# Four-layer trunk with gated feed-forward blocks, three mixer kinds and memory attention

A Trainium2 kernel in Tile, and a series of changes to it. Each change is traced through the code, then its result is given.

The kernel runs `DEPTH` = 4 layers, each a gated feed-forward block, a mixer of one of three kinds with attention over a memory, and a second feed-forward block, on 256 rows held as two 128-row tiles in `self.x`. Weight units stream by DMA on `nc.sync` into `raw` tiles, and `split` turns each one into a rounded `hi` part on ScalarE and a remainder `lo` on VectorE, held in a ring of `RING` = 10 slots per tag. `mm3`, `down` and `go` add three float32r products per operand pair into PSUM, which stands for one product close to float32. Normalisation and residual work is cut into stages that wait in `self.bg`, and each `slot` call issues the next waiting stage, if there is one, between matmuls and pumps the weight ring. Tile slots and data dependencies order the engines, and the whole body is issued inside `tc.manual_schedule()`.

## The inputs

The reference program's inputs, by name, type and shape:

~~~text
x: float32 [1, 256, 1024]
mem: float32 [1, 256, 1024]
positions: int32 [1, 256]
norm_g: float32 [4, 6, 1024]
mem_norm_g: float32 [4, 1024]
w_mem_kv: float32 [4, 1024, 512]
ffn_w_gate_up: float32 [4, 2, 1024, 5632]
ffn_w_down: float32 [4, 2, 2816, 1024]
a_w_in: float32 [2, 1024, 1792]
a_spatial_w: float32 [2, 12, 128, 128]
a_spatial_b: float32 [2, 12, 128]
a_v_norm_g: float32 [2, 768]
a_w_out: float32 [2, 1024, 1024]
b_w_in: float32 [1, 1024, 2560]
b_w_out: float32 [1, 512, 1024]
c_w_in: float32 [1, 1024, 2572]
c_forget_bias: float32 [1, 12]
c_w_out: float32 [1, 1024, 1024]
~~~

## The kernel

This version passes the check below.

~~~python
from collections import deque
from contextlib import ExitStack
import numpy as np
import concourse.bass as bass
import concourse.tile as tile
from concourse import mybir
from concourse._compat import with_exitstack
F32 = mybir.dt.float32
F32R = mybir.dt.float32r
I32 = mybir.dt.int32
BF16 = mybir.dt.bfloat16
AF = mybir.ActivationFunctionType
ALU = mybir.AluOpType
AX = mybir.AxisListType
P = 128
SEQ = 256
D = 1024
KD = D // P
DFF = 2816
NF = DFF // P
DEPTH = 4
NH = 12
HD = 64
MIX = NH * HD
MEMW = 256
EPS = 1e-6
LN_EPS = 1e-5
BIG = 1e30
RING = 10
RAW = 4
HELD = 8
GRP = 4
MIX_GROUPS = {
    0: [((768, 1280),), ((1280, 1536), (0, 256)), ((256, 768),)],
    1: [((0, 512),), ((512, 1024),), ((1024, 1536),), ((1536, 2048),), ((2048, 2304),)],
    2: [((1536, 2048),), ((2048, 2316),)],
}
MIX_COLS = {
    0: [1536, 1664],
    1: [2304, 2432],
    2: [128 * i for i in range(12)] + [2316, 2444],
}
N_OUT = {0: 8, 1: 4, 2: 8}
def ffn_chunks(l, f):
    order = [("g0", l, f, i) for i in range(4)] + [("u0", l, f, i) for i in range(4)]
    nd = 0
    for j in range(GRP, NF):
        order += [("G", l, f, j), ("U", l, f, j)]
        if j >= 7 and nd < NF - HELD:
            order.append(("D", l, f, nd))
            nd += 1
    while nd < NF:
        order.append(("D", l, f, nd))
        nd += 1
    return order
def group_units(width):
    per = 1024 // width
    k = 0
    while k < KD:
        n = min(per, KD - k)
        yield k, n
        k += n
def group_width(rng):
    return sum(b - a for a, b in rng)
def plan():
    order = []
    for l in range(DEPTH):
        kind = l % 3
        order += ffn_chunks(l, 0)
        order += [("M", l, i) for i in range(4)]
        for g, rng in enumerate(MIX_GROUPS[kind]):
            order += [("R", l, g, k, n) for k, n in group_units(group_width(rng))]
        order += [("C", l, c) for c in range(len(MIX_COLS[kind]))]
        order += [("O", l, j) for j in range(N_OUT[kind])]
        order += ffn_chunks(l, 1)
    return order
def unit_shape(key):
    if key[0] in ("g0", "u0", "M"):
        return 2, 512
    if key[0] == "R":
        return key[4], group_width(MIX_GROUPS[key[1] % 3][key[2]])
    if key[0] in ("G", "U", "C"):
        return 8, 128
    return 1, 1024
def pack_weights(i):
    w_in = {0: i["a_w_in"][0], 1: i["b_w_in"][0], 2: i["c_w_in"][0], 3: i["a_w_in"][1]}
    w_out = {0: i["a_w_out"][0], 1: i["b_w_out"][0], 2: i["c_w_out"][0], 3: i["a_w_out"][1]}
    def rows(w, k, n):
        return w[k * P:(k + n) * P].reshape(n, P, -1).transpose(1, 0, 2)
    parts = []
    for key in plan():
        c = key[0]
        l = key[1]
        if c in ("g0", "u0"):
            w = i["ffn_w_gate_up"][l, key[2]]
            o = 0 if c == "g0" else DFF
            a = rows(w[:, o:o + 512], 2 * key[3], 2)
        elif c in ("G", "U"):
            w = i["ffn_w_gate_up"][l, key[2]]
            o = (0 if c == "G" else DFF) + P * key[3]
            a = rows(w[:, o:o + P], 0, 8)
        elif c == "D":
            a = rows(i["ffn_w_down"][l, key[2]], key[3], 1)
        elif c == "M":
            a = rows(i["w_mem_kv"][l], 2 * key[2], 2)
        elif c == "R":
            w = np.concatenate([w_in[l][:, x:y] for x, y in MIX_GROUPS[l % 3][key[2]]], axis=1)
            a = rows(w, key[3], key[4])
        elif c == "C":
            o = MIX_COLS[l % 3][key[2]]
            a = rows(w_in[l][:, o:o + P], 0, 8)
        else:
            a = rows(w_out[l], key[2], 1)
        assert a.shape == (P,) + unit_shape(key), (key, a.shape)
        parts.append(a.reshape(-1))
    return np.concatenate(parts)
def constants():
    s = np.arange(P)[:, None]
    t = np.arange(P)[None, :]
    ident = np.eye(P, dtype=np.float32)
    tri1 = np.concatenate([(s <= t), np.ones((P, P), bool)], axis=1).astype(np.float32)
    q = np.arange(P)[:, None, None]
    k = np.arange(SEQ)[None, None, :]
    dist = q + P - k
    g = np.arange(3)[None, :, None]
    ok = np.where(g == 0, (dist >= 0) & (dist <= 128),
                  (dist >= 0) & (dist % np.where(g == 1, 4, 16) == 0))
    mask_b = np.where(ok, 0.0, BIG).astype(np.float32)
    mask_c = np.where(dist[:, 0] >= 0, 0.0, BIG).astype(np.float32)
    inv = (10000.0 ** (-np.arange(0, HD, 2, dtype=np.float64) / HD)).astype(np.float32)
    return {"ident": ident, "tri1": tri1, "mask_b": mask_b, "mask_c": mask_c, "inv_freq": inv.reshape(1, -1)}
class Trunk:
    def __init__(self, ctx, tc, io):
        self.ctx, self.tc, self.nc, self.io = ctx, tc, tc.nc, io
        pool = lambda name, bufs=1, **kw: ctx.enter_context(tc.tile_pool(name=name, bufs=bufs, **kw))
        self.const = pool("const")
        self.wp = pool("wp")
        self.main = pool("main")
        self.small = pool("small", 4)
        self.ps = pool("ps", space=bass.MemoryType.PSUM)
        self.dram = pool("dram", space=bass.MemoryType.DRAM)
        self.plan = plan()
        self.offs = []
        o = 0
        for key in self.plan:
            a, b = unit_shape(key)
            self.offs.append(o)
            o += P * a * b
        self.loaded = self.split_n = self.taken = self.released = 0
        self.raws = deque()
        self.ready = deque()
        self.bg = deque()
    def rot(self, *shape):
        t = self.ps.tile([P, 512], F32, tag="rot", name="rot", bufs=4)
        return t
    def acc(self):
        return self.ps.tile([P, 1024], F32, tag="acc", name="acc", bufs=2)
    def load_next(self):
        if self.loaded == len(self.plan):
            return
        a, b = unit_shape(self.plan[self.loaded])
        n = a * b
        o = self.offs[self.loaded]
        t = self.wp.tile([P, 1024], F32, tag="raw", name="raw", bufs=RAW)
        self.nc.sync.dma_start(out=t[:, :n], in_=self.io["w"][o:o + P * n].rearrange("(p n) -> p n", p=P))
        self.raws.append((t, n))
        self.loaded += 1
    def split_next(self):
        t, n = self.raws.popleft()
        hi = self.wp.tile([P, 1024], F32R, tag="hi", name="hi", bufs=RING)
        lo = self.wp.tile([P, 1024], F32R, tag="lo", name="lo", bufs=RING)
        self.split(hi[:, :n], lo[:, :n], t[:, :n])
        self.ready.append((hi, lo))
        self.split_n += 1
        self.load_next()
    def pump(self, lag=1, most=2):
        while most and self.split_n < len(self.plan) and self.split_n < self.released + RING - lag:
            self.split_next()
            most -= 1
    def split(self, hi, lo, src):
        self.nc.scalar.activation(out=hi, in_=src, func=AF.Copy)
        self.nc.vector.tensor_tensor(out=lo, in0=src, in1=hi.bitcast(F32), op=ALU.subtract)
    def take(self, *key):
        assert self.plan[self.taken] == key, (self.plan[self.taken], key)
        while not self.ready:
            self.split_next()
        a, b = unit_shape(key)
        self.taken += 1
        return tuple(t[:, :a * b].rearrange("p (a b) -> p a b", a=a) for t in self.ready.popleft())
    def slot(self, free=0):
        self.released += free
        if self.bg:
            self.bg.popleft()()
        self.pump()
    def flush(self, n=0):
        while len(self.bg) > n:
            self.bg.popleft()()
    def mm3(self, out, a, b, start, stop):
        mm = self.nc.tensor.matmul
        mm(out, a[0], b[0], start=start, stop=False)
        mm(out, a[0], b[1], start=False, stop=False)
        mm(out, a[1], b[0], start=False, stop=stop)
    def rows_chunk(self, out, x, k, t, w, kk, start, stop):
        lh = tuple(v[:, k, t * P:(t + 1) * P] for v in x)
        self.mm3(out, lh, tuple(v[:, kk, :] for v in w), start, stop)
    def cols_unit(self, out, x, w):
        for k in range(KD):
            self.mm3(out, tuple(v[:, k, :] for v in w), tuple(v[:, k, :] for v in x), k == 0, k == KD - 1)
    def rsqrt(self, out, ss, eps_tile):
        g = self.nc.gpsimd
        g.tensor_tensor(out=out, in0=ss, in1=eps_tile, op=ALU.add)
        g.tensor_tensor(out=out, in0=out, in1=self.neghalf, op=ALU.pow)
    def gain(self, l, n, tag):
        t = self.main.tile([P, D], F32, tag=tag, name=tag)
        self.nc.sync.dma_start(out=t, in_=self.io["norm_g"][l, n].partition_broadcast(P))
        return t
    def ln_stages(self, st, t, ps, post_scale, post_eps, gpost, gpre):
        nc = self.nc
        if "rows" not in st:
            st["rows"] = None
        junk = lambda: self.main.tile([P, D], BF16, tag="junk", name="junk")
        ss = self.small.tile([P, 1], F32, tag="ss", name="ss")
        r = self.small.tile([P, 1], F32, tag="r", name="r")
        ss2 = self.small.tile([P, 1], F32, tag="ss2", name="ss2")
        r2 = self.small.tile([P, 1], F32, tag="r2", name="r2")
        x = self.x[t]
        def rows():
            if st["rows"] is None:
                st["rows"] = self.main.tile([P, 2, D], F32, tag="rows", name="rows")
            return st["rows"][:, t, :]
        def s1():
            nc.scalar.activation(out=junk(), in_=ps, func=AF.Square, scale=post_scale, accum_out=ss)
            nc.vector.tensor_tensor(out=rows(), in0=ps, in1=gpost, op=ALU.mult)
            self.rsqrt(r, ss, post_eps)
        def s2():
            nc.vector.scalar_tensor_tensor(out=x, in0=rows(), scalar=r, in1=x, op0=ALU.mult, op1=ALU.add)
        def s3():
            nc.scalar.activation(out=junk(), in_=x, func=AF.Square, scale=1 / 32, accum_out=ss2)
            self.rsqrt(r2, ss2, self.eps1)
        def s4():
            nc.vector.scalar_tensor_tensor(out=rows(), in0=x, scalar=r2, in1=gpre, op0=ALU.mult, op1=ALU.mult)
        out = []
        if ps is not None:
            out += [s1, s2]
        if gpre is not None:
            out += [s3, s4]
        return out
    def transpose_rows(self, rows, xt, t, n=KD):
        nc = self.nc
        for k0 in range(0, n, 4):
            ps = self.rot()
            for k in range(k0, k0 + 4):
                nc.tensor.transpose(ps[:, (k - k0) * P:(k - k0 + 1) * P], rows[:, k * P:(k + 1) * P], self.ident)
            src = ps.rearrange("p (k t) -> p k t", k=4)
            self.split(xt[0][:, k0:k0 + 4, t * P:(t + 1) * P], xt[1][:, k0:k0 + 4, t * P:(t + 1) * P], src)
    def new_xt(self):
        return tuple(self.main.tile([P, KD, SEQ], F32R, tag=n, name=n) for n in ("xth", "xtl"))
    def boundary(self, ys, post, pre):
        st = {}
        gpost = None if post is None else post[0]
        scale, eps = (None, None) if post is None else post[1:]
        stages = [
            self.ln_stages(st, t, None if ys is None else ys[t], scale, eps, gpost, pre) for t in range(2)
        ]
        return st, stages
    def setup(self):
        nc, io, c = self.nc, self.io, self.const
        self.x = [c.tile([P, D], F32, name=f"x{t}") for t in range(2)]
        for t in range(2):
            nc.sync.dma_start(out=self.x[t], in_=io["x"][t * P:(t + 1) * P, :])
        self.gpre = self.gain(0, 0, "gpre")
        self.ident = c.tile([P, P], F32, name="ident")
        nc.sync.dma_start(out=self.ident, in_=io["ident"])
        for _ in range(RAW):
            self.load_next()
        self.neghalf = c.tile([P, 1], F32, name="neghalf")
        self.eps1 = c.tile([P, 1], F32, name="eps1")
        self.eps16 = c.tile([P, 1], F32, name="eps16")
        nc.gpsimd.memset(self.neghalf, -0.5)
        nc.gpsimd.memset(self.eps1, EPS)
        nc.gpsimd.memset(self.eps16, 16 * EPS)
        self.boundary_state = self.boundary(None, None, self.gpre)
        for t in range(2):
            for s in self.boundary_state[1][t]:
                s()
        self.pump(most=2)
    def setup2(self):
        nc, io, c = self.nc, self.io, self.const
        self.tri1 = c.tile([P, SEQ], F32, name="tri1")
        nc.sync.dma_start(out=self.tri1, in_=io["tri1"])
        self.mg = c.tile([P, DEPTH * KD], F32, name="mg")
        nc.sync.dma_start(out=self.mg, in_=io["mem_g"])
        self.R = c.tile([P, SEQ], F32, name="R")
        ones = self.tri1[:, P:2 * P]
        ps = self.rot()
        for k in range(KD):
            m = self.mem_chunk(k)
            sq = self.main.tile([P, SEQ], F32, tag="memf", name="memf", bufs=1)
            nc.scalar.activation(out=sq, in_=m, func=AF.Square, scale=1 / 32)
            nc.tensor.matmul(ps[:, :SEQ], ones, sq, start=(k == 0), stop=(k == KD - 1))
        nc.vector.tensor_scalar(out=self.R, in0=ps[:, :SEQ], scalar1=EPS, scalar2=None, op0=ALU.add)
        nc.gpsimd.tensor_tensor(out=self.R, in0=self.R, in1=self.neghalf.to_broadcast([P, SEQ]), op=ALU.pow)
    def rope_tables(self):
        nc, io, c = self.nc, self.io, self.const
        self.cos = c.tile([P, 2, HD], F32, name="cos")
        self.sin = c.tile([P, 2, HD], F32, name="sin")
        H = HD // 2
        with self.tc.tile_pool(name="rope", bufs=1) as rp:
            pi = rp.tile([P, 2], I32, name="pi")
            nc.sync.dma_start(out=pi, in_=io["pos"])
            inv = rp.tile([P, H], F32, name="inv")
            nc.sync.dma_start(out=inv, in_=io["inv_freq"][0].partition_broadcast(P))
            pf = rp.tile([P, 2], F32, name="pf")
            nc.vector.tensor_copy(out=pf, in_=pi)
            a = rp.tile([P, 2, H], F32, name="a")
            for t in range(2):
                nc.vector.tensor_scalar(out=a[:, t], in0=inv, scalar1=pf[:, t:t + 1], scalar2=None, op0=ALU.mult)
            parts = []
            rest = 2 * np.pi
            for bits in (8, 11, 11):
                e = np.floor(np.log2(rest)) + 1 - bits
                p = float(np.floor(rest * 2.0 ** -e) * 2.0 ** e)
                parts.append(p)
                rest -= p
            parts.append(float(np.float32(rest)))
            magic = 12582912.0
            kt = rp.tile([P, 2, H], F32, name="kt")
            def reduce(dst, src, unit, shift):
                nc.vector.tensor_scalar(out=kt, in0=src, scalar1=float(np.float32(1 / (2 * np.pi * unit))),
                                        scalar2=shift, op0=ALU.mult, op1=ALU.add)
                nc.vector.tensor_scalar(out=kt, in0=kt, scalar1=magic, scalar2=None, op0=ALU.add)
                nc.vector.tensor_scalar(out=kt, in0=kt, scalar1=magic, scalar2=None, op0=ALU.subtract)
                for p in parts:
                    nc.vector.scalar_tensor_tensor(out=dst, in0=kt, scalar=-p * unit, in1=src,
                                                   op0=ALU.mult, op1=ALU.add)
                    src = dst
            reduce(a, a, 4096.0, 0.0)
            for tab, shift in ((self.cos, 0.25), (self.sin, 0.0)):
                b = rp.tile([P, 2, H], F32, name="b", bufs=2)
                reduce(b, a, 1.0, shift)
                lim = 3.1415925
                if shift:
                    nc.vector.tensor_scalar(out=b, in0=b, scalar1=float(np.float32(np.pi / 2)), scalar2=None, op0=ALU.add)
                nc.vector.tensor_scalar(out=b, in0=b, scalar1=lim, scalar2=-lim, op0=ALU.min, op1=ALU.max)
                nc.scalar.activation(out=tab[:, :, H:], in_=b, func=AF.Sin)
                nc.vector.tensor_scalar(out=tab[:, :, :H], in0=tab[:, :, H:], scalar1=1.0 if shift else -1.0,
                                        scalar2=None, op0=ALU.mult)
    def mem_chunk(self, k):
        m = self.main.tile([P, SEQ], F32, tag="memraw", name="memraw", bufs=3)
        self.nc.sync.dma_start(out=m, in_=self.io["mem_t"][k * P:(k + 1) * P, :])
        return m
    def ffn(self, l, f, post_next, pre_next, last=False):
        nc, tc = self.nc, self.tc
        st, stages = self.boundary_state
        with tc.tile_pool(name=f"ffn{l}{f}", bufs=1) as fp:
            h0 = tuple(fp.tile([P, GRP, SEQ], F32R, name=n) for n in ("h0h", "h0l"))
            xt = self.new_xt()
            self.transpose_rows(st["rows"][:, 0, :], xt, 0)
            self.bg.extend(stages[1])
            held = [self.take("g0", l, f, i) for i in range(4)]
            hrow = [None, None]
            def group0(t):
                g = self.rot()
                for i in range(4):
                    for kk in range(2):
                        k = 2 * i + kk
                        self.rows_chunk(g, xt, k, t, held[i], kk, k == 0, k == 7)
                    self.slot(t)
                T = fp.tile([P, 512], F32, tag="T", name="T", bufs=2)
                hrow[t] = T
                nc.scalar.activation(out=T, in_=g, func=AF.Tanh, scale=0.5)
                nc.vector.scalar_tensor_tensor(out=T, in0=T, scalar=1.0, in1=g, op0=ALU.add, op1=ALU.mult)
                u = self.rot()
                if t == 0:
                    held.extend(self.take("u0", l, f, i) for i in range(4))
                for i in range(4):
                    for kk in range(2):
                        k = 2 * i + kk
                        self.rows_chunk(u, xt, k, t, held[4 + i], kk, k == 0, k == 7)
                    self.slot(t)
                nc.vector.tensor_tensor(out=T, in0=T, in1=u, op=ALU.mult)
            def group0_t(t):
                self.transpose_rows(hrow[t], h0, t, GRP)
            group0(0)
            self.flush()
            self.transpose_rows(st["rows"][:, 1, :], xt, 1)
            group0(1)
            group0_t(0)
            gpost = self.gain(l, post_next[0], "gpost")
            gpre = self.gain(*pre_next, "gpre") if pre_next else None
            hs = {}
            ys = [None, None]
            def hT(j, t):
                if j < GRP:
                    return tuple(h[:, j, t * P:(t + 1) * P] for h in h0)
                return tuple(h[:, t * P:(t + 1) * P] for h in hs[j])
            def down(j, t, w):
                a = hT(j, t)
                mm = nc.tensor.matmul
                for x, y in ((a[0], w[0]), (a[0], w[1]), (a[1], w[0])):
                    for n in range(2):
                        mm(ys[t][:, n * 512:(n + 1) * 512], x, y[:, 0, n * 512:(n + 1) * 512],
                           start=(j == 0 and x is a[0] and y is w[0]),
                           stop=(j == NF - 1 and x is a[1]))
            nd = 0
            for j in range(GRP, NF):
                ps = self.rot().rearrange("p (a b) -> p a b", a=2)
                self.cols_unit(ps[:, 0, :], xt, self.take("G", l, f, j))
                self.slot(1)
                self.cols_unit(ps[:, 1, :], xt, self.take("U", l, f, j))
                T = fp.tile([P, SEQ], F32, tag="t", name="t", bufs=3)
                nc.scalar.activation(out=T, in_=ps[:, 0, :], func=AF.Tanh, scale=0.5)
                nc.vector.scalar_tensor_tensor(out=T, in0=T, scalar=1.0, in1=ps[:, 0, :], op0=ALU.add, op1=ALU.mult)
                nc.vector.tensor_tensor(out=T, in0=T, in1=ps[:, 1, :], op=ALU.mult)
                hs[j] = tuple(fp.tile([P, SEQ], F32R, tag=n, name=n, bufs=10) for n in ("hh", "hl"))
                self.split(hs[j][0], hs[j][1], T)
                self.slot(1)
                if j == GRP:
                    group0_t(1)
                    ys = [self.acc() for _ in range(2)]
                if j >= 7 and nd < NF - HELD:
                    w = self.take("D", l, f, nd)
                    for t in range(2):
                        down(nd, t, w)
                    nd += 1
                    self.slot(1)
            held = [self.take("D", l, f, j) for j in range(nd, NF)]
            for j in range(nd, NF):
                down(j, 0, held[j - nd])
                self.slot()
            st, stages = self.boundary(ys, (gpost, 1 / 16, self.eps16), gpre)
            self.boundary_state = st, stages
            self.bg.extend(stages[0])
            for j in range(nd, NF):
                down(j, 1, held[j - nd])
                self.slot(1)
            self.flush()
        if last:
            for t in range(2):
                if t:
                    self.bg.extend(stages[1])
                    self.flush()
                nc.sync.dma_start(out=self.io["out"][t * P:(t + 1) * P, :], in_=self.x[t])
    def mem_kv(self, l):
        nc = self.nc
        stages = self.boundary_state[1]
        self.bg.extend(stages[1])
        km = self.main.tile([P, 2, SEQ], F32, tag="km", name="km")
        vm = self.main.tile([P, 2, SEQ], F32, tag="vm", name="vm")
        ps = [self.rot() for _ in range(4)]
        got = deque()
        def prep(k):
            m = self.mem_chunk(k)
            f = self.main.tile([P, SEQ], F32, tag="memf", name="memf", bufs=1)
            nc.vector.scalar_tensor_tensor(out=f, in0=m, scalar=self.mg[:, l * KD + k:l * KD + k + 1], in1=self.R,
                                           op0=ALU.mult, op1=ALU.mult)
            h = tuple(self.main.tile([P, SEQ], F32R, tag=n, name=n, bufs=3) for n in ("mh", "ml"))
            self.split(h[0], h[1], f)
            got.append(h)
        for k in range(3):
            prep(k)
        for i in range(4):
            w = self.take("M", l, i)
            for kk in range(2):
                k = 2 * i + kk
                m = got.popleft()
                for c in range(2):
                    self.mm3(ps[c][:, :SEQ], tuple(v[:, kk, c * P:(c + 1) * P] for v in w), m, k == 0, k == KD - 1)
                for t in range(2):
                    self.mm3(ps[2 + t][:, :SEQ], tuple(v[:, t * P:(t + 1) * P] for v in m),
                             tuple(v[:, kk, 256:512] for v in w), k == 0, k == KD - 1)
                if k + 3 < KD:
                    prep(k + 3)
                self.slot(kk)
        self.flush()
        for c in range(2):
            nc.scalar.activation(out=km[:, c, :], in_=ps[c][:, :SEQ], func=AF.Copy)
            nc.vector.tensor_copy(out=vm[:, c, :], in_=ps[2 + c][:, :SEQ])
        return km, vm
    def in_rows(self, l, g, xt):
        rng = MIX_GROUPS[l % 3][g]
        n = group_width(rng)
        ps = [self.rot() for _ in range(2)]
        for k, m in group_units(n):
            w = self.take("R", l, g, k, m)
            for t in range(2):
                for kk in range(m):
                    self.rows_chunk(ps[t][:, :n], xt, k + kk, t, w, kk, k + kk == 0, k + kk == KD - 1)
            self.slot(1)
        return ps
    def in_cols(self, l, c, xt, out):
        self.cols_unit(out, xt, self.take("C", l, c))
        self.slot(1)
    def q_mem(self, l, c0, xt):
        qm = self.main.tile([P, 2, SEQ], F32, tag="qm", name="qm")
        ps = self.rot().rearrange("p (a b) -> p a b", a=2)
        for c in range(2):
            self.in_cols(l, c0 + c, xt, ps[:, c, :])
        self.nc.scalar.activation(out=qm, in_=ps, func=AF.Copy, scale=-0.125)
        return qm
    def mem_steps(self, mp, qm, km, vm, o, y0, rows):
        nc = self.nc
        def step(t, pr):
            s = {}
            def S():
                s["s"] = self.rot().rearrange("p (a b) -> p a b", a=2)
                for e in range(2):
                    nc.tensor.matmul(s["s"][:, e, :], qm[pr * HD:(pr + 1) * HD, e, t * P:(t + 1) * P],
                                     km[pr * HD:(pr + 1) * HD, e, :], start=True, stop=True)
                mn = self.small.tile([P, 2], F32, tag="mn", name="mn")
                nc.vector.tensor_reduce(out=mn, in_=s["s"], axis=AX.X, op=ALU.min)
                if pr == 0:
                    self.mden[t] = self.small.tile([P, 4], F32, tag="mden", name="mden")
                p = s["p"] = mp.tile([P, 2, SEQ], F32, tag="mp", name="mp", bufs=2)
                for e in range(2):
                    nc.scalar.activation(out=p[:, e, :], in_=s["s"][:, e, :], func=AF.Exp, scale=-1.0,
                                         bias=mn[:, e:e + 1], accum_out=self.mden[t][:, 2 * e + pr:2 * e + pr + 1])
            def T():
                ps = self.rot()
                for b in range(4):
                    nc.tensor.transpose(ps[:, b * P:(b + 1) * P], s["p"][:, b // 2, (b % 2) * P:(b % 2 + 1) * P],
                                        self.ident)
                s["pt"] = mp.tile([P, 4, P], F32, tag="mpt", name="mpt", bufs=2)
                nc.vector.tensor_copy(out=s["pt"], in_=ps.rearrange("p (a b) -> p a b", a=4))
            def V():
                for e in range(2):
                    h = 2 * e + pr
                    for k in range(2):
                        nc.tensor.matmul(o[t][:, y0 + h * HD:y0 + (h + 1) * HD], s["pt"][:, 2 * e + k, :],
                                         vm[:, k, h * HD:(h + 1) * HD], start=(k == 0), stop=(k == 1))
            def F():
                if pr == 1:
                    rd = self.small.tile([P, 4], F32, tag="mrd", name="mrd")
                    nc.vector.reciprocal(out=rd, in_=self.mden[t])
                    nc.vector.tensor_tensor(
                        out=rows[:, t, y0:y0 + MEMW].rearrange("p (h d) -> p h d", h=4),
                        in0=o[t][:, y0:y0 + MEMW].rearrange("p (h d) -> p h d", h=4),
                        in1=rd.unsqueeze(2).to_broadcast([P, 4, HD]), op=ALU.mult)
            return S, T, V, F
        self.mden = [None, None]
        return [[step(t, pr) for pr in range(2)] for t in range(2)]
    def run_steps(self, steps, at=None):
        at = at or {}
        n = len(steps)
        for i in range(min(2, n)):
            steps[i][0]()
        for i in range(n):
            steps[i][1]()
            if i + 2 < n:
                steps[i + 2][0]()
            if i in at:
                at[i]()
            steps[i][2]()
            steps[i][3]()
            self.pump()
    def out_proj(self, l, rows, n, post, scale, eps, pre, mid):
        nc = self.nc
        yt = self.new_xt()
        self.transpose_rows(rows[:, 0, :], yt, 0, n)
        mid()
        held = [self.take("O", l, j) for j in range(n)]
        ys = [self.acc() for _ in range(2)]
        def go(t, j):
            w = held[j]
            a = tuple(v[:, j, t * P:(t + 1) * P] for v in yt)
            for x, y in ((a[0], w[0]), (a[0], w[1]), (a[1], w[0])):
                for h in range(2):
                    nc.tensor.matmul(ys[t][:, h * 512:(h + 1) * 512], x, y[:, 0, h * 512:(h + 1) * 512],
                                     start=(j == 0 and x is a[0] and y is w[0]),
                                     stop=(j == n - 1 and x is a[1]))
        for j in range(n):
            go(0, j)
            self.slot()
        self.transpose_rows(rows[:, 1, :], yt, 1, n)
        st, stages = self.boundary(ys, (post, scale, eps), pre)
        self.boundary_state = st, stages
        self.bg.extend(stages[0])
        for j in range(n):
            go(1, j)
            self.slot(1)
        self.flush()
    def mixer(self, l, j):
        kind = l % 3
        with self.tc.tile_pool(name=f"mix{l}", bufs=1) as mp:
            load = getattr(self, "abc"[kind] + "_load")(mp, j)
            km, vm = self.mem_kv(l)
            gpost = self.gain(l, 3, "gpost")
            gpre = self.gain(l, 4, "gpre")
            st, _ = self.boundary_state
            xt = self.new_xt()
            for t in range(2):
                self.transpose_rows(st["rows"][:, t, :], xt, t)
            getattr(self, "mix_" + "abc"[kind])(mp, l, load, xt, km, vm, gpost, gpre)
    def a_load(self, mp, j):
        nc, io = self.nc, self.io
        sw = mp.tile([P, NH, P], F32, name="sw")
        nc.sync.dma_start(out=sw, in_=io["sw"][j])
        b = mp.tile([P, NH], F32, name="sb")
        nc.sync.dma_start(out=b, in_=io["sb"][j])
        vg = mp.tile([P, MIX], F32, name="vg")
        nc.sync.dma_start(out=vg, in_=io["vg"][j].partition_broadcast(P))
        return sw, b, vg
    def mix_a(self, mp, l, load, xt, km, vm, gpost, gpre):
        nc = self.nc
        sw, sb, vg = load
        vr = mp.tile([P, 2, MIX], F32, name="vr")
        ur = mp.tile([P, 2, MIX], F32, name="ur")
        def gelu(ps, parts):
            z2 = mp.tile([P, 512], F32, tag="z2", name="z2", bufs=2)
            nc.scalar.activation(out=z2, in_=ps, func=AF.Square)
            nc.vector.tensor_scalar(out=z2, in0=z2, scalar1=0.044715, scalar2=1.0, op0=ALU.mult, op1=ALU.add)
            nc.vector.tensor_tensor(out=z2, in0=z2, in1=ps, op=ALU.mult)
            nc.scalar.activation(out=z2, in_=z2, func=AF.Tanh, scale=float(np.sqrt(2 / np.pi)))
            for a, b, dst in parts:
                nc.vector.scalar_tensor_tensor(out=dst, in0=z2[:, a:b], scalar=1.0, in1=ps[:, a:b],
                                               op0=ALU.add, op1=ALU.mult)
        def norm(t):
            bs = self.small.tile([P, 3, 6], F32, tag="bs", name="bs", bufs=2)
            for i in range(3):
                nc.vector.bn_stats(out=bs[:, i, :], in_=vr[:, t, i * 256:(i + 1) * 256])
            mv = self.small.tile([P, 2], F32, tag="mv", name="mv", bufs=2)
            nc.vector.bn_aggr(out=mv, in_=bs)
            r = self.small.tile([P, 1], F32, tag="vr", name="vr_", bufs=2)
            nc.vector.tensor_scalar(out=r, in0=mv[:, 1:2], scalar1=4.0, scalar2=16 * LN_EPS, op0=ALU.mult, op1=ALU.add)
            nc.gpsimd.tensor_tensor(out=r, in0=r, in1=self.neghalf, op=ALU.pow)
            nc.vector.scalar_tensor_tensor(out=vr[:, t, :], in0=vr[:, t, :], scalar=mv[:, 0:1], in1=vg,
                                           op0=ALU.subtract, op1=ALU.mult)
            nc.vector.tensor_scalar(out=vr[:, t, :], in0=vr[:, t, :], scalar1=r, scalar2=None, op0=ALU.mult)
        def prep():
            nc.vector.tensor_tensor(out=sw, in0=sw, in1=self.tri1[:, :P].unsqueeze(1).to_broadcast([P, NH, P]),
                                    op=ALU.mult)
            nc.vector.tensor_scalar(out=sb, in0=sb, scalar1=0.5, scalar2=None, op0=ALU.mult)
        self.bg.append(prep)
        ps = self.in_rows(l, 0, xt)
        for t in range(2):
            gelu(ps[t], [(0, 512, vr[:, t, 0:512])])
        ps = self.in_rows(l, 1, xt)
        for t in range(2):
            gelu(ps[t], [(0, 256, vr[:, t, 512:768]), (256, 512, ur[:, t, 0:256])])
        self.bg.extend([lambda: norm(0), lambda: norm(1)])
        ps = self.in_rows(l, 2, xt)
        self.flush()
        for t in range(2):
            gelu(ps[t], [(0, 512, ur[:, t, 256:768])])
        qm = self.q_mem(l, 0, xt)
        rows = self.main.tile([P, 2, D], F32, tag="rows", name="rows")
        o = [self.acc() for _ in range(2)]
        steps = self.mem_steps(mp, qm, km, vm, o, MIX, rows)
        for q in range(3):
            m = self.rot().rearrange("p (h c d) -> p h c d", h=4, c=2)
            for i in range(4):
                h = 4 * q + i
                nc.tensor.matmul(m[:, i], sw[:, h, :], vr[:, :, h * HD:(h + 1) * HD], start=True, stop=True)
            for i in range(4):
                h = 4 * q + i
                nc.vector.scalar_tensor_tensor(out=rows[:, :, h * HD:(h + 1) * HD], in0=m[:, i], scalar=sb[:, h:h + 1],
                                               in1=ur[:, :, h * HD:(h + 1) * HD], op0=ALU.add, op1=ALU.mult)
        self.run_steps(steps[0] + steps[1])
        self.out_proj(l, rows, 8, gpost, 1 / 32, self.eps1, gpre, lambda: None)
    def b_load(self, mp, j):
        m = mp.tile([P, 3, SEQ], F32, name="mb")
        self.nc.sync.dma_start(out=m, in_=self.io["mask_b"])
        return m
    def mix_b(self, mp, l, mask, xt, km, vm, gpost, gpre):
        nc = self.nc
        qk = mp.tile([P, 12, SEQ], F32, name="qk")
        vr = mp.tile([P, 2, MIX], F32, name="vr")
        H = HD // 2
        def rope(ps, t):
            a = mp.tile([P, 512], F32, tag="ra", name="ra", bufs=2)
            b = mp.tile([P, 512], F32, tag="rb", name="rb", bufs=1)
            p3, a3, b3 = (v.rearrange("p (h d) -> p h d", d=HD) for v in (ps, a, b))
            nc.vector.tensor_tensor(out=a3, in0=p3, in1=self.cos[:, t, :].unsqueeze(1).to_broadcast([P, 8, HD]), op=ALU.mult)
            for lo, hi in ((0, H), (H, HD)):
                nc.vector.tensor_tensor(out=b3[:, :, lo:hi], in0=p3[:, :, H - lo:HD - lo],
                                        in1=self.sin[:, t, lo:hi].unsqueeze(1).to_broadcast([P, 8, H]), op=ALU.mult)
            nc.vector.tensor_tensor(out=a, in0=a, in1=b, op=ALU.add)
            return a
        def turn(g, rr):
            ps = self.acc().rearrange("p (t k c) -> p t k c", t=2, k=4)
            for t in range(2):
                for k in range(4):
                    nc.tensor.transpose(ps[:, t, k, :], rr[t][:, k * P:(k + 1) * P], self.ident)
                for a, b in ((0, 4),) if g != 1 else ((0, 2), (2, 4)):
                    c = 4 * g + a
                    nc.scalar.activation(out=qk[:, c:c + b - a, t * P:(t + 1) * P], in_=ps[:, t, a:b, :], func=AF.Copy,
                                         scale=-0.125 if c < 6 else 1.0)
        prev = None
        for g in range(3):
            ps = self.in_rows(l, g, xt)
            rr = [rope(ps[t], t) for t in range(2)]
            if prev is not None:
                turn(*prev)
            prev = (g, rr)
        ps = self.in_rows(l, 3, xt)
        turn(*prev)
        for t in range(2):
            nc.scalar.activation(out=vr[:, t, 0:512], in_=ps[t], func=AF.Copy)
        ps = self.in_rows(l, 4, xt)
        for t in range(2):
            nc.vector.tensor_copy(out=vr[:, t, 512:768], in_=ps[t][:, 0:256])
        qm = self.q_mem(l, 0, xt)
        rows = self.main.tile([P, 2, D], F32, tag="rows", name="rows")
        o = [self.rot() for _ in range(2)]
        den = [self.small.tile([P, 4], F32, tag="bden", name="bden", bufs=2) for _ in range(2)]
        def step(t, hs):
            s = {}
            nk = t + 1
            w = nk * P
            def S():
                sp = self.acc()[:, :3 * w].rearrange("p (g k) -> p g k", g=3)
                for g in range(3):
                    h = 4 * g + hs
                    e = (h % 2) * HD
                    nc.tensor.matmul(sp[:, g, :], qk[e:e + HD, h // 2, t * P:(t + 1) * P], qk[e:e + HD, 6 + h // 2, :w],
                                     start=True, stop=True)
                p = s["p"] = mp.tile([P, 3, SEQ], F32, tag="bp", name="bp", bufs=2)
                mn = self.small.tile([P, 1], F32, tag="bmn", name="bmn")
                nc.vector.tensor_tensor_reduce(out=p[:, :, :w], in0=sp, in1=mask[:, :, SEQ - w:], scale=1.0, scalar=3e38,
                                               op0=ALU.add, op1=ALU.min, accum_out=mn)
                nc.scalar.activation(out=p[:, :, :w], in_=p[:, :, :w], func=AF.Exp, scale=-1.0, bias=mn,
                                     accum_out=den[t][:, hs:hs + 1])
            def T():
                pt = s["pt"] = mp.tile([P, 6, P], F32, tag="bpt", name="bpt", bufs=2)
                blocks = [(g, k) for g in range(3) for k in range(nk)]
                for b0 in range(0, len(blocks), 4):
                    n = min(4, len(blocks) - b0)
                    ps = self.rot()
                    for i in range(n):
                        g, k = blocks[b0 + i]
                        nc.tensor.transpose(ps[:, i * P:(i + 1) * P], s["p"][:, g, k * P:(k + 1) * P], self.ident)
                    src = ps[:, :n * P].rearrange("p (a b) -> p a b", b=P)
                    if b0:
                        nc.scalar.activation(out=pt[:, b0:b0 + n, :], in_=src, func=AF.Copy)
                    else:
                        nc.vector.tensor_copy(out=pt[:, b0:b0 + n, :], in_=src)
            def V():
                for b in range(3 * nk):
                    g, k = b // nk, b % nk
                    h = 4 * g + hs
                    nc.tensor.matmul(o[t][:, hs * HD:(hs + 1) * HD], s["pt"][:, b, :], vr[:, k, h * HD:(h + 1) * HD],
                                     start=(b == 0), stop=(b == 3 * nk - 1))
            def F():
                if hs == 3:
                    rd = self.small.tile([P, 4], F32, tag="brd", name="brd", bufs=2)
                    nc.vector.reciprocal(out=rd, in_=den[t])
                    nc.vector.tensor_tensor(
                        out=rows[:, t, 0:256].rearrange("p (h d) -> p h d", h=4),
                        in0=o[t][:, 0:256].rearrange("p (h d) -> p h d", h=4),
                        in1=rd.unsqueeze(2).to_broadcast([P, 4, HD]), op=ALU.mult)
            return S, T, V, F
        msteps = self.mem_steps(mp, qm, km, vm, o, 256, rows)
        steps = []
        for t in range(2):
            b = [step(t, hs) for hs in range(4)]
            steps += [msteps[t][0], b[0], b[1], msteps[t][1], b[2], b[3]]
        self.run_steps(steps)
        self.out_proj(l, rows, 4, gpost, 1 / 32, self.eps1, gpre, lambda: None)
    def c_load(self, mp, j):
        m = mp.tile([P, SEQ], F32, name="mc")
        self.nc.sync.dma_start(out=m, in_=self.io["mask_c"])
        fb = mp.tile([P, NH], F32, name="fb")
        self.nc.sync.dma_start(out=fb, in_=self.io["fbias"][j].partition_broadcast(P))
        return m, fb
    def mix_c(self, mp, l, load, xt, km, vm, gpost, gpre):
        nc = self.nc
        mask, fb = load
        qT = mp.tile([P, 6, SEQ], F32, name="qT")
        kT = mp.tile([P, 6, SEQ], F32, name="kT")
        vr = mp.tile([P, 2, MIX], F32, name="vr")
        lf = mp.tile([P, 2, NH], F32, name="lf")
        ta = mp.tile([P, 2, NH], F32, name="ta")
        ct = mp.tile([NH, SEQ], F32, name="ct")
        cr = mp.tile([P, 2, NH], F32, name="cr")
        cb = mp.tile([P, NH, SEQ], F32, name="cb")
        ps = self.in_rows(l, 0, xt)
        for t in range(2):
            nc.scalar.activation(out=vr[:, t, 0:512], in_=ps[t], func=AF.Copy)
        ps = self.in_rows(l, 1, xt)
        for t in range(2):
            nc.vector.tensor_tensor(out=lf[:, t, :], in0=ps[t][:, 256:268], in1=fb, op=ALU.add)
            nc.vector.tensor_copy(out=vr[:, t, 512:768], in_=ps[t][:, 0:256])
        nc.scalar.activation(out=ta, in_=lf, func=AF.Abs)
        nc.scalar.activation(out=ta, in_=ta, func=AF.Exp, scale=-1.0)
        nc.scalar.activation(out=ta, in_=ta, func=AF.Ln, bias=1.0)
        nc.vector.scalar_tensor_tensor(out=lf, in0=lf, scalar=0.0, in1=ta, op0=ALU.min, op1=ALU.subtract)
        def sums():
            tri, ones = self.tri1[:, :P], self.tri1[:, P:]
            a = self.rot()
            nc.tensor.matmul(a[:NH, :SEQ], lf[:, 0, :], self.tri1, start=True, stop=False)
            nc.tensor.matmul(a[:NH, P:SEQ], lf[:, 1, :], tri, start=False, stop=True)
            nc.scalar.activation(out=ct, in_=a[:NH, :SEQ], func=AF.Copy)
            b = self.rot()
            nc.tensor.matmul(b[:, 0:NH], tri, lf[:, 0, :], start=True, stop=True)
            nc.tensor.matmul(b[:, NH:2 * NH], ones, lf[:, 0, :], start=True, stop=False)
            nc.tensor.matmul(b[:, NH:2 * NH], tri, lf[:, 1, :], start=False, stop=True)
            nc.vector.tensor_copy(out=cr, in_=b[:, :2 * NH].rearrange("p (t h) -> p t h", t=2))
            d = self.dram.tile([NH, SEQ], F32, name="cd")
            nc.gpsimd.dma_start(out=d, in_=ct)
            nc.gpsimd.dma_start(out=cb, in_=d.rearrange("h s -> (h s)").partition_broadcast(P).rearrange("p (h s) -> p h s", h=NH))
        for c in range(12):
            if c % 2 == 0:
                ps = self.rot().rearrange("p (a b) -> p a b", a=2)
            self.in_cols(l, c, xt, ps[:, c % 2, :])
            if c % 2:
                dst, i = (qT, c - 1) if c < 6 else (kT, c - 7)
                nc.scalar.activation(out=dst[:, i:i + 2, :], in_=ps, func=AF.Copy, scale=-0.125 if c < 6 else 1.0)
            if c == 1:
                sums()
        qm = self.q_mem(l, 12, xt)
        rows = self.main.tile([P, 2, D], F32, tag="rows", name="rows")
        o = [self.acc() for _ in range(2)]
        den = [self.small.tile([P, NH], F32, tag="cden", name="cden", bufs=2) for _ in range(2)]
        def step(t, h):
            s = {}
            w = (t + 1) * P
            e = (h % 2) * HD
            def S():
                sp = self.rot()[:, :w]
                nc.tensor.matmul(sp, qT[e:e + HD, h // 2, t * P:(t + 1) * P], kT[e:e + HD, h // 2, :w], start=True, stop=True)
                p = s["p"] = mp.tile([P, SEQ], F32, tag="cp", name="cp", bufs=3)
                mn = self.small.tile([P, 1], F32, tag="cmn", name="cmn")
                nc.vector.scalar_tensor_tensor(out=p[:, :w], in0=sp, scalar=cr[:, t, h:h + 1], in1=cb[:, h, :w],
                                               op0=ALU.subtract, op1=ALU.add)
                nc.vector.tensor_tensor_reduce(out=p[:, :w], in0=p[:, :w], in1=mask[:, SEQ - w:], scale=1.0, scalar=3e38,
                                               op0=ALU.add, op1=ALU.min, accum_out=mn)
                nc.scalar.activation(out=p[:, :w], in_=p[:, :w], func=AF.Exp, scale=-1.0, bias=mn,
                                     accum_out=den[t][:, h:h + 1])
            def T():
                ps = self.rot()
                for k in range(t + 1):
                    nc.tensor.transpose(ps[:, k * P:(k + 1) * P], s["p"][:, k * P:(k + 1) * P], self.ident)
                s["pt"] = mp.tile([P, SEQ], F32, tag="cpt", name="cpt", bufs=3)
                nc.scalar.activation(out=s["pt"][:, :w], in_=ps[:, :w], func=AF.Copy)
            def V():
                for k in range(t + 1):
                    nc.tensor.matmul(o[t][:, h * HD:(h + 1) * HD], s["pt"][:, k * P:(k + 1) * P],
                                     vr[:, k, h * HD:(h + 1) * HD], start=(k == 0), stop=(k == t))
            def F():
                if h == NH - 1:
                    rd = self.small.tile([P, NH], F32, tag="crd", name="crd", bufs=2)
                    nc.vector.reciprocal(out=rd, in_=den[t])
                    nc.vector.tensor_tensor(
                        out=rows[:, t, 0:MIX].rearrange("p (h d) -> p h d", h=NH),
                        in0=o[t][:, 0:MIX].rearrange("p (h d) -> p h d", h=NH),
                        in1=rd.unsqueeze(2).to_broadcast([P, NH, HD]), op=ALU.mult)
            return S, T, V, F
        msteps = self.mem_steps(mp, qm, km, vm, o, MIX, rows)
        steps = []
        for t in range(2):
            steps += msteps[t] + [step(t, h) for h in range(NH)]
        self.run_steps(steps)
        self.out_proj(l, rows, 8, gpost, 1 / 32, self.eps1, gpre, lambda: None)
    def run(self):
        nj = {0: 0, 1: 0, 2: 0}
        self.setup()
        self.setup2()
        self.rope_tables()
        for l in range(DEPTH):
            self.ffn(l, 0, (1,), (l, 2))
            self.mixer(l, nj[l % 3])
            nj[l % 3] += 1
            last = l == DEPTH - 1
            self.ffn(l, 1, (5,), None if last else (l + 1, 0), last)
@with_exitstack
def trunk_kernel(ctx: ExitStack, tc: tile.TileContext, io):
    with tc.manual_schedule():
        Trunk(ctx, tc, io).run()
def kernel(**inputs):
    import concourse.bacc as bacc
    from concourse.bass_utils import run_bass_kernel_spmd
    i = {k: np.asarray(v) for k, v in inputs.items()}
    host = {
        "x": i["x"][0],
        "pos": i["positions"].reshape(2, P).T,
        "norm_g": i["norm_g"],
        "mem_t": i["mem"][0].T,
        "mem_g": i["mem_norm_g"].reshape(DEPTH * KD, P).T,
        "sw": i["a_spatial_w"].transpose(0, 3, 1, 2),
        "sb": i["a_spatial_b"].transpose(0, 2, 1),
        "vg": i["a_v_norm_g"],
        "fbias": i["c_forget_bias"],
        "w": pack_weights(i),
    }
    host.update(constants())
    nc = bacc.Bacc("TRN2", target_bir_lowering=False, num_devices=1)
    arrays, io = {}, {}
    for name, a in host.items():
        a = np.ascontiguousarray(a)
        arrays[f"in_{name}"] = a
        io[name] = nc.dram_tensor(f"in_{name}", a.shape, mybir.dt.from_np(a.dtype), kind="ExternalInput").ap()
    io["out"] = nc.dram_tensor("out_x", (SEQ, D), F32, kind="ExternalOutput").ap()
    with tile.TileContext(nc) as tc:
        trunk_kernel(tc, io)
    r = run_bass_kernel_spmd(nc, [arrays], core_ids=[0])
    return r.results[0]["out_x"].reshape(1, SEQ, D)
~~~

## The check

Each version is built for the chip and then run in the instruction-level simulator with its race detector on. The run must end, and the outputs must be finite and agree with the reference within bounds. A version can fail by a data race (a PSUM bank conflict among them), a semaphore race, a deadlock, NaN or inf, wrong values, a read of memory that it has not written, or a refusal by the build. The simulator fills memory that was never written with NaN and refuses most reads of bytes that still belong to an earlier tile. Tile gives a tile its slot at its first write; tiles of one tag take their slots in the order in which the code first writes them, while other ready work may be reordered; a deadlock over slots is found when the kernel is built.

## Change 1, to the kernel above

~~~diff
--- before.py
+++ after.py
@@ -6,7 +6,7 @@
 from concourse import mybir
 from concourse._compat import with_exitstack
 F32 = mybir.dt.float32
-F32R = mybir.dt.float32r
+F32R = mybir.dt.float32
 I32 = mybir.dt.int32
 BF16 = mybir.dt.bfloat16
 AF = mybir.ActivationFunctionType
@@ -179,7 +179,7 @@
             most -= 1
     def split(self, hi, lo, src):
         self.nc.scalar.activation(out=hi, in_=src, func=AF.Copy)
-        self.nc.vector.tensor_tensor(out=lo, in0=src, in1=hi.bitcast(F32), op=ALU.subtract)
+        pass
     def take(self, *key):
         assert self.plan[self.taken] == key, (self.plan[self.taken], key)
         while not self.ready:
@@ -197,9 +197,7 @@
             self.bg.popleft()()
     def mm3(self, out, a, b, start, stop):
         mm = self.nc.tensor.matmul
-        mm(out, a[0], b[0], start=start, stop=False)
-        mm(out, a[0], b[1], start=False, stop=False)
-        mm(out, a[1], b[0], start=False, stop=stop)
+        mm(out, a[0], b[0], start=start, stop=stop)
     def rows_chunk(self, out, x, k, t, w, kk, start, stop):
         lh = tuple(v[:, k, t * P:(t + 1) * P] for v in x)
         self.mm3(out, lh, tuple(v[:, kk, :] for v in w), start, stop)
@@ -397,11 +395,11 @@
             def down(j, t, w):
                 a = hT(j, t)
                 mm = nc.tensor.matmul
-                for x, y in ((a[0], w[0]), (a[0], w[1]), (a[1], w[0])):
+                for x, y in ((a[0], w[0]),):
                     for n in range(2):
                         mm(ys[t][:, n * 512:(n + 1) * 512], x, y[:, 0, n * 512:(n + 1) * 512],
                            start=(j == 0 and x is a[0] and y is w[0]),
-                           stop=(j == NF - 1 and x is a[1]))
+                           stop=(j == NF - 1))
             nd = 0
             for j in range(GRP, NF):
                 ps = self.rot().rearrange("p (a b) -> p a b", a=2)
@@ -563,11 +561,11 @@
         def go(t, j):
             w = held[j]
             a = tuple(v[:, j, t * P:(t + 1) * P] for v in yt)
-            for x, y in ((a[0], w[0]), (a[0], w[1]), (a[1], w[0])):
+            for x, y in ((a[0], w[0]),):
                 for h in range(2):
                     nc.tensor.matmul(ys[t][:, h * 512:(h + 1) * 512], x, y[:, 0, h * 512:(h + 1) * 512],
                                      start=(j == 0 and x is a[0] and y is w[0]),
-                                     stop=(j == n - 1 and x is a[1]))
+                                     stop=(j == n - 1))
         for j in range(n):
             go(0, j)
             self.slot()
~~~

The change makes `F32R` plain float32, drops the subtraction that writes `lo` in `split`, and leaves `mm3`, `down` and `go` with the single product of the `hi` parts. Two things are to be checked: whether no remaining instruction reads a tile that only the removed subtraction wrote, and whether the single float32 products in `mm3`, `down` and `go` open and close each PSUM accumulation group correctly.

`split` now holds one `nc.scalar.activation`, which writes `hi`. `split_next` still creates `lo`, and `take` and `rows_chunk` still build views of it, but a view moves no data. Split tiles are consumed by the matmuls in `mm3`, `down` and `go`: `mm3` names only `a[0]` and `b[0]`, and the two loops run over the single pair `(a[0], w[0])`. So no instruction reads a `lo` part, and because a tile gets its slot at its first write, these tiles take no slot. With float32 tiles `hi` is a copy of the whole source, so one product carries the full value.

`mm3` passes `start` and `stop` through, true at k = 0 and k = 7 of `KD` = 8. In `down`, `x is a[0] and y is w[0]` is true for the only pair, so each 512-column half, one 2 KiB bank, opens at j = 0 and closes at j = 21: `nd` reaches 14 in the main loop and the eight held units finish the row. `go` opens at 0 and closes at `n - 1`. Every group is closed before its reader.

Verdict: it passes the check.

Result: the version passed the check.

## Change 2, to the kernel above

~~~diff
--- before.py
+++ after.py
@@ -581,6 +581,8 @@
         self.flush()
     def mixer(self, l, j):
         kind = l % 3
+        gpost = self.gain(l, 3, "gpost")
+        gpre = self.gain(l, 4, "gpre")
         with self.tc.tile_pool(name=f"mix{l}", bufs=1) as mp:
             load = getattr(self, "abc"[kind] + "_load")(mp, j)
             km, vm = self.mem_kv(l)
~~~

The change adds a load of `gpost` and of `gpre` at the top of `mixer`, while the loads after `mem_kv` stay. Two things are to be checked: whether the last reads of the earlier `gpost` and `gpre` tiles, in `stages[1]`, can finish without any DMA queued on `nc.sync` behind the added loads, and whether the added tiles, which nothing reads, free their slots for the later loads.

`pool("main")` gives a tag one buffer unless `bufs=` is passed, and `gain` fills its tile by a DMA on `nc.sync`. When `mixer` starts for layer 0, the `gpost` slot belongs to the tile loaded in `ffn`. Of the boundary that reads this tile, only `stages[0]` has run there; the tile's last read is `s1` of `stages[1]`, with `in1=gpost` on `nc.vector`, issued by the first `self.slot(kk)` in `mem_kv`.

Before that slot, `mem_kv` issues `prep(0)` to `prep(3)`. `tc.manual_schedule()` is taken here to leave each engine's instructions in code order, and the Trainium skill's page "PSUM — Partial Sum Buffer" calls VectorE's queue strict FIFO. `prep(0)` on `nc.vector` needs `m`, whose DMA stands behind the added loads; the skill's page "DMA: Bandwidth & Descriptors" puts a DMA's wait on the issuing sequencer. The circle closes: the `gpost` load waits for its slot, the slot for `s1`, `s1` for `prep(0)`, `prep(0)` for `m`, and `m` for the load. The `gpre` load has the same fault through `s4`, but is issued second.

Each added tile has one accessor, its DMA, so no reader would hold its slot; that DMA never starts.

Verdict: it deadlocks.

Result: the version deadlocked.

~~~text
DeadlockException: Deadlock detected!
Tile gpost_2138 (needed by I-2139, InstDMACopy from kernel.py::215) is waiting for a slot of tag 'gpost' (without tag= or offset=, a tile's tag is its name) of pool 'main' (bufs=1); all of that tag's slots are held by gpost_466.
If the tiles on a line above must be live at the same time, raise bufs= for their tag or give some of them another tag.
  line 895, in kernel: with tile.TileContext(nc) as tc:
~~~

## Change 3, to the kernel above

~~~diff
--- before.py
+++ after.py
@@ -6,7 +6,7 @@
 from concourse import mybir
 from concourse._compat import with_exitstack
 F32 = mybir.dt.float32
-F32R = mybir.dt.float32r
+F32R = mybir.dt.float32
 I32 = mybir.dt.int32
 BF16 = mybir.dt.bfloat16
 AF = mybir.ActivationFunctionType
~~~

The change defines `F32R` as plain float32, so all `hi` and `lo` tiles become float32 while `split` and the three-product matmuls stay as written. Two things are to be checked: whether the three products in `mm3`, `down` and `go` still sum to the full product when `hi` is an unrounded copy, and whether `hi.bitcast(F32)` and the matmuls are accepted by the build with float32 operands.

`split` copies `src` into `hi` with `AF.Copy` and then writes `src` minus `hi` into `lo`, all in float32 now. Whatever the copy leaves out lands in `lo`, so `hi` plus `lo` is the source; an exact copy leaves `lo` = 0. The products `a[0]` by `b[0]`, `a[0]` by `b[1]` and `a[1]` by `b[0]` then add up to the full product plus two zero terms, and the omitted `a[1]` by `b[1]` is zero too. Every `lo` is written before use, and the `start` and `stop` tests in `mm3`, `down` and `go` are unchanged.

`hi.bitcast(F32)` was already read against `src` of the same shape, so both types are 4 bytes wide; the bitcast now changes nothing, and every slot keeps its size. Float32 matmul operands already occur in `setup2` with `ones` and `sq` and in `mem_steps` with `qm` and `km`. The widest moving operand, 512 columns in `rows_chunk`, `down` and `go`, meets the limit that the Trainium skill's page "TensorE: Matmul & The Clock Gate" gives for all dtypes. Instructions, tags and order stay the same.

Verdict: it passes the check.

Result: the version passed the check.
